# A change to a kernel

A Trainium2 kernel in raw Bass for eight cores. Each change is traced through the code before it is run; then its result is given, and at the end why.

## The inputs

From the reference program:

~~~python
D_MODEL = 1024
BATCH = 1
SEQ = 512
DEPTH = 2
ATT_HEADS = 8
ATT_KV_HEADS = 2
HEAD_DIM = 64
WINDOW = 128
ROT_DIM = HEAD_DIM // 4
ROPE_THETA = 500000.0
SGU_GROUPS = 8
SGU_GROUP_DIM = 64
CHUNK = 128
CONV_WIDTH = 3
CONV_DIM = D_MODEL
D_FF = 2816
PLE_DIM = 256
N_EVEN = (DEPTH + 1) // 2
N_ODD = DEPTH // 2
ALPHA = (2 * DEPTH) ** 0.25
BETA = (8 * DEPTH) ** -0.25
LN_EPS = 1e-5
Q_W = ATT_HEADS * HEAD_DIM
KV_W = ATT_KV_HEADS * HEAD_DIM
SGU_W = SGU_GROUPS * SGU_GROUP_DIM
AB_IN = Q_W + 2 * KV_W + 2 * SGU_W
AB_OUT = Q_W + SGU_W
kernel_name = "hybrid_gmlp_swa_shortconv_deepnorm"
_drawn_inputs = setup_inputs
def setup_inputs(seed: int = 0) -> dict:
    key = jax.random.key(seed)
    ks = jax.random.split(key, 24)
    nrm = jax.random.normal
    f32 = jnp.float32
    x = nrm(ks[0], (BATCH, SEQ, D_MODEL), f32)
    p = nrm(ks[1], (DEPTH, BATCH, SEQ, PLE_DIM), f32)
    offset = jax.random.randint(ks[2], (BATCH, 1), 0, 4096, dtype=jnp.int32)
    positions = offset + jnp.arange(SEQ, dtype=jnp.int32)[None, :]
    ln_g = 1.0 + 0.02 * nrm(ks[3], (DEPTH, 3, D_MODEL), f32)
    ln_b = 0.02 * nrm(ks[4], (DEPTH, 3, D_MODEL), f32)
    ffn_w_gate = nrm(ks[5], (DEPTH, 2, D_MODEL, D_FF), f32) * D_MODEL ** -0.5
    ffn_w_up = nrm(ks[6], (DEPTH, 2, D_MODEL, D_FF), f32) * D_MODEL ** -0.5
    ffn_w_down = nrm(ks[7], (DEPTH, 2, D_FF, D_MODEL), f32) * (D_FF ** -0.5 * BETA)
    ab_w_in = nrm(ks[8], (N_EVEN, D_MODEL, AB_IN), f32) * D_MODEL ** -0.5
    ab_sinks = nrm(ks[9], (N_EVEN, ATT_HEADS), f32)
    sgu_ln_g = 1.0 + 0.02 * nrm(ks[10], (N_EVEN, SGU_W), f32)
    sgu_ln_b = 0.02 * nrm(ks[11], (N_EVEN, SGU_W), f32)
    sgu_w_s = nrm(ks[12], (N_EVEN, SGU_GROUPS, CHUNK, CHUNK), f32) * CHUNK ** -0.5
    sgu_b_s = 1.0 + 0.1 * nrm(ks[13], (N_EVEN, SGU_GROUPS, CHUNK), f32)
    ab_w_out = nrm(ks[14], (N_EVEN, AB_OUT, D_MODEL), f32) * (AB_OUT ** -0.5 * BETA)
    sc_w_in = nrm(ks[15], (N_ODD, D_MODEL, 3 * CONV_DIM), f32) * D_MODEL ** -0.5
    sc_conv_w = nrm(ks[16], (N_ODD, CONV_WIDTH, CONV_DIM), f32) * CONV_WIDTH ** -0.5
    sc_w_out = nrm(ks[17], (N_ODD, CONV_DIM, D_MODEL), f32) * (CONV_DIM ** -0.5 * BETA)
    ple_w_proj = nrm(ks[18], (DEPTH, PLE_DIM, D_MODEL), f32) * PLE_DIM ** -0.5
    ple_w_gate = nrm(ks[19], (DEPTH, D_MODEL, D_MODEL), f32) * D_MODEL ** -0.5
    return {"x": x, "p": p, "positions": positions, "ln_g": ln_g, "ln_b": ln_b,
            "ffn_w_gate": ffn_w_gate, "ffn_w_up": ffn_w_up, "ffn_w_down": ffn_w_down,
            "ab_w_in": ab_w_in, "ab_sinks": ab_sinks, "sgu_ln_g": sgu_ln_g, "sgu_ln_b": sgu_ln_b,
            "sgu_w_s": sgu_w_s, "sgu_b_s": sgu_b_s, "ab_w_out": ab_w_out,
            "sc_w_in": sc_w_in, "sc_conv_w": sc_conv_w, "sc_w_out": sc_w_out,
            "ple_w_proj": ple_w_proj, "ple_w_gate": ple_w_gate}
def setup_inputs(seed=0):
    import zlib
    import numpy as np
    out = dict(_drawn_inputs(seed))
    spreads = {}
    factors = {'ab_sinks': 8.0, 'sgu_ln_g': 8.0, 'sgu_ln_b': 8.0, 'sgu_b_s': 3.789}
    for name, (base, spread) in spreads.items():
        noise = np.random.default_rng([zlib.crc32(name.encode()), seed]).standard_normal(out[name].shape)
        drawn = base * np.exp(spread * noise) if base else spread * noise
        out[name] = __import__('jax').numpy.asarray(drawn.astype(out[name].dtype))
    for name, factor in factors.items():
        out[name] = (out[name] * factor).astype(out[name].dtype)
    return out
~~~

## The kernel

This version passes the check below. Parts that the changes do not touch are left out, as marked.

~~~python
from contextlib import ExitStack
import concourse.bass as bass
import numpy as np
from concourse import mybir
F32 = mybir.dt.float32
F32R = mybir.dt.float32r
I32 = mybir.dt.int32
ALU = mybir.AluOpType
ACT = mybir.ActivationFunctionType
AX = mybir.AxisListType
P = 128
CORES = 8
SEQ = 512
OWN = SEQ // CORES
HALO = 2
MAIN = OWN + HALO
EARLY = 128
WIN = EARLY + MAIN
D = 1024
DT = D // P
HALF = 512
QUADS = 2
QUARTER = 256
PER = DT // QUADS
DEPTH = 2
D_FF = 2816
FT = D_FF // P
FJOBS = FT // 2
SLAB = 2048
RAW = 12
GROWN = 3
# ... lines 32 to 37 left out
GROUPS, GROUP_DIM = 8, 64
# ... lines 39 to 64 left out
    slot, after, load = [], [], []
# ... lines 66 to 83 left out
    return c1, c2, float(TWO_PI - c1 - c2)
def build_program(nc, weights, xT, pT, positions, ln_gb, sinks, sgu_gb, sgu_wT, sgu_b, conv_w,
                  consts, att_mask, sgu_mask, starts, outT):
# ... lines 87 to 93 stand in the diff
        return (PARTS[n] - 1) % RING
    ctx = ExitStack()
    with ctx:
        def sb(name, shape, dt=F32):
            return ctx.enter_context(nc.sbuf_tensor(name, shape, dt))
        def sem(name):
            return ctx.enter_context(nc.semaphore(name))
        w_hi = sb("w_hi", [P, RING, SLAB], F32R)
        w_lo, raw = [], []
        def padded(size):
            return (size + 31) // 32 * 32
        def add_slot(at):
            w_lo.append(nc.alloc_sbuf_tensor_at(f"w_lo{len(w_lo)}", [P, SLAB], F32R, offset=at))
            raw.append(nc.alloc_sbuf_tensor_at(f"raw{len(raw)}", [P, SLAB], F32, offset=at))
# ... lines 108 to 120 left out
        o_hi, o_lo = (nc.alloc_sbuf_tensor_at(f"o_{part}", [P, FT, MAIN], F32R, offset=at + i * main_size)
# ... lines 122 to 126 left out
        wide_low, wide = sb("wide_low", [P, 2, 2, WIN]), sb("wide", [P, 2, 2, WIN])
# ... lines 128 to 130 left out
        normed = {"E": nc.alloc_sbuf_tensor_at("normed_E", [P, D], F32, offset=normed_at), "M": sb("normed_M", [P, D])}
        low_rows = nc.alloc_sbuf_tensor_at("low_rows", [P, QUADS, HALF], F32R, offset=normed_at)
        stats6 = {g: sb(f"stats6_{g}", [P, 2, 6]) for g in "EM"}
        stats2 = {g: sb(f"stats2_{g}", [P, 2]) for g in "EM"}
        dev = {g: sb(f"dev_{g}", [P, 2]) for g in "EM"}
        shift = {g: sb(f"shift_{g}", [P, 1]) for g in "EM"}
# ... lines 137 to 148 left out
        spatial = {g: sb(f"spatial_{g}", [P, GROUPS, MAIN]) for g in "EM"}
        smask = {g: normed["E"][:, i * MAIN:(i + 1) * MAIN] for i, g in enumerate("EM")}
        sbias = sb("sbias", [P, GROUPS])
        ones = sb("ones", [P, 1])
        sgu_gain = sb("sgu_gain", [P, 2 * HALF])
# ... lines 154 to 159 left out
        kq = {"kE": normed["M"][:, 0:P], "kM": normed["M"][:, P:2 * P], "q": normed["M"][:, HALF:D]}
# ... lines 161 to 163 left out
        vz = {g: sb(f"vz_{g}", [P, KV, P]) for g in "EM"}
        probs = sb("probs", [P, KV, QT, WIN])
# ... lines 166 to 171 stand in the diff
        conv_c = probs[:, :, :, :].rearrange("p g j t -> p (g j t)")[:, 0:D]
        conv_cz, conv_b = sgu_gain, normed["M"]
        czT = sb("czT", [P, DT, HALO + MAIN])
        conv_y, conv_t = spatial["E"], spatial["M"]
        fold, whole = conv_c, conv_cz
        ple_s, ple_t = conv_c, conv_cz
        bank = [ctx.enter_context(nc.psum_tensor(f"bank{b}", [P, 512], F32)) for b in range(8)]
        loaded = [sem(f"loaded{s}") for s in range(RAW + GROWN)]
        hi_ready, lo_ready, slab_used = sem("hi_ready"), sem("lo_ready"), sem("slab_used")
# ... lines 181 to 186 left out
        ident_ready, spatial_ready = sem("ident_ready"), sem("spatial_ready")
# ... lines 188 to 190 left out
        xT_ready = {g: [sem(f"xT_ready_{g}{h}") for h in range(QUADS)] for g in "EM"}
        x_hi_ready = {g: [sem(f"x_hi_ready_{g}{h}") for h in range(QUADS)] for g in "EM"}
        x_lo_ready = {g: [sem(f"x_lo_ready_{g}{h}") for h in range(QUADS)] for g in "EM"}
# ... lines 194 to 202 left out
        var_ready = {g: sem(f"var_ready_{g}") for g in "EM"}
        std_ready = {g: sem(f"std_ready_{g}") for g in "EM"}
        shift_ready = {g: sem(f"shift_ready_{g}") for g in "EM"}
        normed_ready = {g: [sem(f"normed_ready_{g}{h}") for h in range(QUADS)] for g in "EM"}
        x_turned = {g: sem(f"x_turned_{g}") for g in "EM"}
# ... lines 208 to 214 left out
        probs_turned, probsT_E, probsT_M, pv_done = (sem(n) for n in ("probs_turned", "probsT_E", "probsT_M", "pv_done"))
        gelu_v, sgu_var, sgu_std, sgu_scale = (sem(n) for n in ("gelu_v", "sgu_var", "sgu_std", "sgu_scale"))
# ... lines 217 to 223 stand in the diff
        up_copied, up_whole = sem("up_copied"), sem("up_whole")
        gate_copied, gate_whole = sem("gate_copied"), sem("gate_whole")
        sig_ready, ple_ready, ple_turned = sem("sig_ready"), sem("ple_ready"), sem("ple_turned")
        TOK = {"E": EARLY, "M": MAIN, "O": OWN}
        AT = {"E": 0, "M": EARLY, "O": EARLY + HALO}
# ... lines 229 to 231 left out
        FIRST_DOWN_BANKS, DOWN_BANKS = {"E": (4, 5), "M": (6, 7)}, {"M": (1, 3), "O": (3, 5)}
        FIRST_X_BANKS, X_BANKS = {"E": (0, 0, 1), "M": (2, 1, 3)}, {"M": (7, 6, 2), "O": (7, 7, 2)}
# ... lines 234 to 240 stand in the diff
        PT_BANKS, PV_BANK, MIX_BANK, SGUT_BANK = {"E": (0, 2), "M": (4, 6)}, 0, 1, 2
        TILE_BANKS, BLOCKS = (0, 1), SLAB // P
        def last_slab_of(d):
            return FIRST["down", 0, 0] + (FT * (d + 1) - 1) // BLOCKS
# ... lines 245 to 250 left out
        def groups_of(layer, half):
            return "EM" if (layer, half) == (0, 0) else "M"
        def x_banks(layer, half):
            return FIRST_X_BANKS if (layer, half) == (0, 0) else X_BANKS
        def down_banks(layer, half):
# ... lines 256 to 262 stand in the diff
        def quad(buf, h, g):
            return buf[:, h * PER:(h + 1) * PER, AT[g]:AT[g] + TOK[g]]
        def high_cols(g):
            return slice(AT[g], AT[g] + TOK[g]) if g != "O" else slice(0, OWN)
# ... lines 267 to 270 left out
        def inner_quad(buf, h):
            return buf[:, h * PER:(h + 1) * PER, :]
        def main_parts(k, g):
            return o_hi[:, k, :], o_lo[:, k, :]
        def tiles(b, n, width, at=0):
            return bank[b][:, at:at + n * width].rearrange("p (k t) -> p k t", k=n)
# ... lines 277 to 288 left out
        def _(sp):
            sp.dma_start(x[:, :, :], xT).then_inc(x_loaded, 16)
            for n in range(2):
                sp.dma_start(raw[SLOT[n]][:, :], weights[n]).then_inc(loaded[SLOT[n]], 16)
            for n in range(2, N_SLABS):
                if n >= RAW:
                    sp.wait_ge(slab_used, SLOT_AFTER[n])
                sp.dma_start(raw[SLOT[n]][:, :], weights[n]).then_inc(loaded[SLOT[n]], 16)
# ... lines 297 to 311 left out
            sp.wait_ge(out_stored, 16 * QUADS)
        N_CONST, N_MIXER = 8, 6
        @block.gpsimd
        def _(pool):
# ... lines 316 to 321 left out
            nc.gpsimd.memset(ones[:, :], 1.0).then_inc(ones_ready, 1)
            pool.wait_ge(mixer_loaded, 16 * N_MIXER)
            for g in "EM":
                n = TOK[g]
                nc.gpsimd.tensor_tensor(spatial[g][0:n, :, :], spatial[g][0:n, :, :],
                                        smask[g][0:n, :].unsqueeze(1).broadcast_to([n, GROUPS, MAIN]),
                                        ALU.mult).then_inc(spatial_ready, 1)
        @block.scalar
        def _(act):
            done, warmed = [0], [0]
            def split_to(last):
                for n in range(done[0], min(last + 1, N_SLABS)):
                    done[0] = n + 1
                    if n in DIRECT:
                        continue
                    act.wait_ge(loaded[SLOT[n]], 16 * SLOT_LOAD[n])
                    if PARTS[n] > RING:
                        act.wait_ge(slab_used, SPLIT[PARTS[n] - 1 - RING] + 1)
                    nc.scalar.activation(w_hi[:, ring(n), :], raw[SLOT[n]][:, :], ACT.Copy).then_inc(hi_ready, 1)
# ... lines 341 to 346 left out
            for h in range(QUADS):
                k = slice(h * PER, (h + 1) * PER)
                nc.scalar.activation(x_hi[:, k, :], x[:, k, :], ACT.Copy).then_inc(first_hi, 1)
            act.wait_ge(loaded[0], 16)
            for h in range(QUADS):
                for i in (2 * h, 2 * h + 1):
                    c = slice(i * PIECE, (i + 1) * PIECE)
                    nc.scalar.activation(w_hi[:, 0, c], raw[0][:, c],
                                         ACT.Copy).then_inc(head_hi if i < HEAD - 1 else hi_ready, 1)
            act.wait_ge(loaded[1], 16)
            for half, signal in enumerate((second_hi, hi_ready)):
                c = slice(half * SLAB // 2, (half + 1) * SLAB // 2)
                nc.scalar.activation(w_hi[:, 1, c], raw[1][:, c], ACT.Copy).then_inc(signal, 1)
            done[0] = 2
            def setup():
                act.wait_ge(const_loaded, 16 * N_CONST)
                act.wait_ge(setup_ready, 5)
                nc.scalar.activation(ident_r[:, :], ident, ACT.Copy).then_inc(ident_ready, 1)
                nc.scalar.activation(p_hi[:, :], p_raw[:, :], ACT.Copy).then_inc(p_hi_ready, 1)
# ... lines 366 to 372 left out
            def first_ffn():
                def inner_high(f):
                    act.wait_ge(wide_ready, f + 1)
                    nc.scalar.activation(first_o_hi[:, f, :], wide[:, f % 2, 0, :], ACT.Copy).then_inc(wide_hi, 1)
                split_to(2)
                for f in range(FT):
# ... lines 379 to 382 left out
                    for i, (done_signal, b) in enumerate(zip((gate_done, slab_used), WIDE_BANKS[f % 2])):
# ... lines 384 to 386 left out
                        nc.scalar.activation(wide_low[:, f % 2, i, :], bank[b][:, WIN:2 * WIN],
                                             ACT.Copy).then_inc(wide_copied, 1)
# ... lines 389 to 394 left out
                for d in range(DT):
# ... lines 396 to 399 left out
                    nc.scalar.activation(wide_low[:, d % 2, 0, :], bank[TILE_BANKS[d % 2]][:, WIN:2 * WIN],
                                         ACT.Copy).then_inc(tile_copied, 1)
                warm(ACT.Sqrt)
            def ffn(layer, half):
                n0, count = FIRST["up", layer, half], FJOBS * (2 * layer + half - 1)
                def inner_high(j):
                    act.wait_ge(inner_turned, count + j + 1)
                    dst, _, src = inner_places(layer, half, j)
                    nc.scalar.activation(dst, src, ACT.Copy).then_inc(inner_hi, 1)
                for j in range(FJOBS):
                    last = n0 + 2 * j + 1
                    split_to(last + 2)
                    act.wait_ge(slab_used, last + 1)
# ... lines 413 to 422 left out
            def packed_ffn(layer, half):
                n0, count = FIRST["up", layer, half], FJOBS * (2 * layer + half - 1)
                def copy_low(j):
                    act.wait_ge(slab_used, n0 + 2 * j + 2)
                    nc.scalar.activation(low_rows[:, 0, :], bank[PACKED_UP_BANK[j % 3]][:, :], ACT.Copy).then_inc(up_copied, 1)
# ... lines 428 to 433 left out
                def inner_high(j):
                    act.wait_ge(inner_turned, count + j + 1)
                    dst, _, src = inner_places(layer, half, j)
                    nc.scalar.activation(dst, src, ACT.Copy).then_inc(inner_hi, 1)
# ... lines 438 to 450 left out
            def deviation(g, i):
                act.wait_ge(var_ready[g], i + 1)
                nc.scalar.activation(dev[g][0:TOK[g], 0:1], stats2[g][0:TOK[g], 1:2], ACT.Sqrt,
                                     bias=eps[0:TOK[g], 1:2]).then_inc(std_ready[g], 1)
# ... lines 455 to 459 left out
            def refresh(g, i, h, r, banks):
                act.wait_ge(x_turned[g], h + 1 if g == "E" else 3 * i + 3)
# ... lines 462 to 467 left out
                nc.scalar.activation(x_high(slice(h * PER, (h + 1) * PER), g), quad(x, h, g), ACT.Copy).then_inc(x_hi_ready[g][h], 1)
            def norm(layer, which, last, banks, next_func):
# ... lines 470 to 472 left out
                if g == "O":
                    for h, (signal, count) in enumerate(((half_summed, i + 1), (slab_used, last + 1))):
                        act.wait_ge(signal, count)
                        nc.scalar.activation(fold[0:OWN, h * HALF:(h + 1) * HALF], bank[banks[g][h]][OWN:2 * OWN, :],
                                             ACT.Copy).then_inc(low_copied, 1)
# ... lines 478 to 485 left out
                if (layer, which) == (0, 0):
                    split_to(last + 3)
                    deviation("E", i)
                    act.wait_ge(spatial_ready, 2)
# ... lines 490 to 494 left out
            def attention_mixer():
                kv, sv_first, su_rest, out = (FIRST[n, 0] for n in ("kv", "sv", "su_rest", "mix_out"))
                act.wait_ge(setup_ready, 5)
                for i, g in enumerate("ME"):
                    split_to(sv_first + i)
                    act.wait_ge(*((main_kv_done, 1) if g == "M" else (slab_used, kv + 1)))
                    for head in range(KV):
                        c = slice(head * HEAD_DIM, (head + 1) * HEAD_DIM)
                        nc.scalar.activation(vz[g][0:TOK[g], head, c], bank[KV_BANKS[g]][0:TOK[g], P + c.start:P + c.stop],
                                             ACT.Copy).then_inc(vz_ready, 1)
                split_to(su_rest)
                act.wait_ge(q_turned, 1)
                nc.scalar.activation(qT[:, :, :], tiles(QT_BANK, QT, MAIN), ACT.Copy).then_inc(qT_ready, 1)
                act.wait_ge(k_turned, 1)
                act.wait_ge(kz_cleared, 1)
                for head in range(KV):
                    rows = slice(head * HEAD_DIM, (head + 1) * HEAD_DIM)
                    nc.scalar.activation(kz[rows, head, :], bank[KT_BANK][rows, 0:WIN], ACT.Copy).then_inc(kz_ready, 1)
# ... lines 513 to 524 left out
                act.wait_ge(slab_used, su_rest)
# ... lines 526 to 528 left out
                act.wait_ge(slab_used, su_rest + 1)
                nc.scalar.activation(su[0:MAIN, :], bank[SU_BANK][0:MAIN, :], ACT.Gelu_apprx_tanh).then_inc(gelu_u, 1)
                for g in range(KV):
                    act.wait_ge(probs_turned, g + 1)
                    nc.scalar.activation(probsT["E"][:, g, :], bank[PT_BANKS["E"][g]][:, 0:QT * MAIN],
                                         ACT.Copy).then_inc(probsT_E, 1)
                warm(ACT.Sqrt)
                for i, g in enumerate("EM"):
                    n = TOK[g]
# ... lines 538 to 540 left out
                def scale_v(i, g):
                    n = TOK[g]
                    act.wait_ge(sgu_scale, i + 1)
                    nc.scalar.activation(sv[g][0:n, :], sv[g][0:n, :], ACT.Identity, scale=dev[g][0:n, 1:2],
                                         bias=shift[g][0:n, :]).then_inc(v_scaled, 1)
# ... lines 546 to 552 stand in the diff
                split_to(out + 3)
            def conv_mixer():
                n0, out = FIRST["conv_in", 1], FIRST["mix_out", 1]
                def copy_out(dst, h, b, last, signal):
                    act.wait_ge(slab_used, last + 1)
                    nc.scalar.activation(dst[0:MAIN, h * HALF:(h + 1) * HALF], bank[b][0:MAIN, :],
                                         ACT.Copy).then_inc(signal, 1)
                def turned_product(h):
                    act.wait_ge(cz_turned, h + 1)
                    nc.scalar.activation(czT[:, h * PER:(h + 1) * PER, HALO:HALO + MAIN], tiles((7, 2)[h], PER, MAIN),
                                         ACT.Copy).then_inc(czT_ready, 1)
                def high(h):
                    act.wait_ge(conv_ready, h + 1)
                    k = slice(h * PER, (h + 1) * PER)
                    nc.scalar.activation(pack_hi[:, k, :], conv_y[:, k, HALO:MAIN], ACT.Copy).then_inc(conv_hi, 1)
# ... lines 568 to 582 left out
            def embedding(layer):
                n0, n, packed = FIRST["ple_gate", layer], TOK[PLE_GROUP[layer]], PLE_GROUP[layer] == "O"
                for h in range(QUADS):
                    split_to(n0 + 2 * h + 3)
                    act.wait_ge(slab_used, n0 + 2 * h + 2)
                    if packed:
                        nc.scalar.activation(low_rows[:, h, :], bank[GATE_BANKS[h]][:, :], ACT.Copy).then_inc(gate_copied, 1)
# ... lines 590 to 605 left out
        def _(dve):
            done, chain = [0], [0]
            def link(ins):
                chain[0] += 1
                ins.then_inc(dve_chain, 1)
                dve.wait_ge(dve_chain, chain[0])
            def split_to(last):
                for n in range(done[0], min(last + 1, N_SLABS)):
                    done[0] = n + 1
                    if n in DIRECT:
                        continue
                    dve.wait_ge(hi_ready, PARTS[n])
                    s = ring(n)
                    nc.vector.tensor_tensor(w_lo[SLOT[n]][:, :], raw[SLOT[n]][:, :], w_hi[:, s, :].bitcast(F32),
                                            ALU.subtract).then_inc(lo_ready, 1)
            def low(dst, whole, high, signal):
                nc.vector.tensor_tensor(dst, whole, high.bitcast(F32), ALU.subtract).then_inc(signal, 1)
# ... lines 623 to 653 left out
            def reduce_by(parts):
                for part, c in parts:
                    link(nc.vector.scalar_tensor_tensor(out=a, in0=part, scalar=-c, in1=a, op0=ALU.mult, op1=ALU.add))
            def coarse_angles():
                link(nc.vector.tensor_tensor(lo, t, hi, ALU.subtract))
# ... lines 659 to 661 left out
            def table_angles():
                pi = float(np.float32(3.1415925))
                link(nc.vector.tensor_scalar(a, a, pi, -pi, ALU.min, ALU.max))
                link(nc.vector.scalar_tensor_tensor(out=t, in0=a, scalar=-1.0, in1=a, op0=ALU.mult, op1=ALU.max))
                nc.vector.tensor_scalar(t, t, -1.0, float(np.pi / 2), ALU.mult, ALU.add).then_inc(angle_ready, 1)
            def parameter_parts():
                link(nc.vector.tensor_scalar(nsink[:, :], nsink[:, :], -1.0, None, ALU.mult))
                dve.wait_ge(p_hi_ready, 1)
                low(p_lo[:, :], p_raw[:, :], p_hi[:, :], p_lo_ready)
            def gate_rest():
# ... lines 672 to 678 stand in the diff
            def first_ffn():
                def inner_low(f):
                    dve.wait_ge(wide_hi, f + 1)
                    low(first_o_lo[:, f, :], wide[:, f % 2, 0, :], first_o_hi[:, f, :], wide_lo)
                preparations = (angles, whole_turns, coarse_angles, reduced_angles, table_angles, parameter_parts)
                for f in range(FT):
                    if f >= 2:
                        dve.wait_ge(wide_lo, f - 1)
                    for i, b in enumerate(WIDE_BANKS[f % 2]):
                        dve.wait_ge(wide_copied, 2 * f + i + 1)
                        nc.vector.tensor_tensor(wide[:, f % 2, i, :], bank[b][:, 0:WIN], wide_low[:, f % 2, i, :],
                                                ALU.add).then_inc(wide_summed, 1)
# ... lines 691 to 698 stand in the diff
                    dve.wait_ge(wide_silu, f + 1)
                    nc.vector.scalar_tensor_tensor(out=wide[:, f % 2, 0, :], in0=wide[:, f % 2, 0, :], scalar=FFN_SCALE,
# ... lines 701 to 703 left out
                for d in range(DT):
# ... lines 705 to 708 left out
                    nc.vector.tensor_tensor(wide[:, d % 2, 0, :], bank[TILE_BANKS[d % 2]][:, 0:WIN], wide_low[:, d % 2, 0, :],
                                            ALU.add).then_inc(tile_whole, 1)
            def ffn(layer, half):
                n0, count = FIRST["up", layer, half], FJOBS * (2 * layer + half - 1)
                def inner_low(j):
                    dve.wait_ge(inner_hi, count + j + 1)
                    high, dst, src = inner_places(layer, half, j)
                    low(dst, src, high, inner_lo)
# ... lines 717 to 767 left out
                nc.vector.tensor_copy(quad(x_hi, h, "M"), quad(x, h, "M")).then_inc(x_hi_ready["M"][h], steps)
                dve.wait_ge(x_hi_ready["M"][h], steps * r)
                nc.vector.tensor_tensor(quad(x_lo, h, "M"), quad(x, h, "M"), quad(x_hi, h, "M").bitcast(F32),
                                        ALU.subtract).then_inc(x_lo_ready["M"][h], steps)
            def sum_statistics(g, banks, h):
                return statistics(g, [(h, sums(g, banks, h))])
            def norm(layer, which, last, banks):
# ... lines 775 to 778 left out
                def whole_sums(h):
                    if g == "O":
                        dve.wait_ge(low_copied, QUADS * PACKED.index((layer, which)) + h + 1)
# ... lines 782 to 785 left out
                    else:
                        dve.wait_ge(*((main_summed, 1) if first else (slab_used, last + 1)))
# ... lines 788 to 808 left out
                if g == "O":
                    normalise(0, HALF).then_inc(normed_ready[g][0], 2)
# ... lines 811 to 832 left out
                low(x_low(k, g), quad(x, 1, g), x_high(k, g), x_lo_ready[g][1])
                if first:
                    dve.wait_ge(early_summed, 1)
                    sum_statistics("E", banks, 0)
                    link(sum_statistics("E", banks, 1))
                    aggregate("E", QUADS, var_ready["E"])
                    dve.wait_ge(std_ready["E"], 1)
                    scale_and_shift("E", shift_ready["E"])
                    split_to(last + 4)
# ... lines 842 to 847 stand in the diff
                s, d = (t.rearrange("p (h e) -> p h e", h=heads) for t in (src, dst))
                c, sn = (t[0:n, "EM".index(g), :].unsqueeze(1).broadcast_to([n, heads, ROT]) for t in (cos, sin))
                t = rot_tmp[0:n, 0:heads, :]
# ... lines 851 to 853 left out
                link(nc.vector.tensor_tensor(d[:, :, 0:ROT], s[:, :, 0:ROT], c, ALU.mult))
                ins = nc.vector.tensor_tensor(d[:, :, 0:ROT], d[:, :, 0:ROT], t, ALU.add)
                ins.then_inc(signal, 1)
            def attention_mixer():
                q, sv_first, su_rest, out = (FIRST[n, 0] for n in ("q", "sv", "su_rest", "mix_out"))
                dve.wait_ge(table_ready, 4)
                dve.wait_ge(slab_used, q + 2)
                rotate(kq["q"][0:MAIN, :], bank[Q_BANK][0:MAIN, :], "M", HEADS, q_rotated)
                split_to(FIRST["kv", 0])
# ... lines 863 to 872 left out
                def mask_and_max(b):
                    h, pair = slice(2 * KV * b, 2 * KV * (b + 1)), probs[0:m, :, 2 * b:2 * b + 2, :]
                    for j in (2 * b, 2 * b + 1):
                        dve.wait_ge(scores_done, j + 1)
                        ins = nc.vector.scalar_tensor_tensor(
# ... lines 878 to 889 left out
                link(nc.vector.tensor_tensor(sm[0:m, 4, :], sm[0:m, 2, :], sm[0:m, 3, :], ALU.add))
                link(nc.vector.reciprocal(sm[0:m, 4, :], sm[0:m, 4, :]))
                link(nc.vector.tensor_scalar(sm[0:m, 4, :], sm[0:m, 4, :], MIX_SCALE, None, ALU.mult))
                for g in range(KV):
                    scale = sm[0:m, 4, :].rearrange("p (j g) -> p j g", g=KV)[:, :, g:g + 1]
                    nc.vector.tensor_tensor(probs[0:m, g, :, :], probs[0:m, g, :, :],
                                            scale.broadcast_to([m, QT, WIN]), ALU.mult).then_inc(probs_ready, 1)
                dve.wait_ge(gelu_v, 1)
                link(statistics("E", [(0, sv["E"][:, :])]))
                aggregate("E", 1, sgu_var)
                for g in range(KV):
                    dve.wait_ge(probs_turned, g + 1)
                    nc.vector.tensor_copy(probsT["M"][0:m, g, :],
                                          bank[PT_BANKS["M"][g]][0:m, 0:QT * MAIN]).then_inc(probsT_M, 1)
                dve.wait_ge(gelu_v, 2)
                link(statistics("M", [(0, sv["M"][0:m, :])]))
                aggregate("M", 1, sgu_var)
# ... lines 907 to 920 stand in the diff
                split_to(out + 2)
                dve.wait_ge(sguT_hi, 1)
                low(inner_quad(o_lo, 1), tiles(SGUT_BANK, PER, MAIN), inner_quad(o_hi, 1), sguT_lo)
                split_to(out + 3)
            def conv_mixer():
                n0, out, m = FIRST["conv_in", 1], FIRST["mix_out", 1], MAIN
                def gated(h):
                    c = slice(h * HALF, (h + 1) * HALF)
                    dve.wait_ge(c_ready, h + 1)
                    dve.wait_ge(slab_used, n0 + 4 * h + 4)
# ... lines 931 to 965 left out
            def embedding(layer):
                n0, r, g = FIRST["ple_gate", layer], X_OF["ple", layer], PLE_GROUP[layer]
                n = TOK[g]
                for h in range(QUADS):
                    c = slice(h * HALF, (h + 1) * HALF)
                    split_to(n0 + 3 + (h if g == "O" else 2 * h))
                    dve.wait_ge(sig_ready, QUADS * layer + h + 1)
                    nc.vector.tensor_tensor(ple_t[0:n, c], ple_s[0:n, c], bank[PLE_BANKS[layer][h]][0:n, :],
                                            ALU.mult).then_inc(ple_ready, 1)
                    dve.wait_ge(ple_turned, QUADS * layer + h + 1)
# ... lines 976 to 988 left out
        def _(pe):
# ... lines 990 to 993 left out
            def direct_slab(n, b, refresh, late):
                pe.wait_ge(loaded[SLOT[n]], 16 * SLOT_LOAD[n])
                for k in range(PER):
                    pe.wait_ge(xT_ready["M"][0], 4 * refresh - 3 + k)
                    last = nc.tensor.matmul(bank[b][0:MAIN, :], cols(x, k, "M"), raw[SLOT[n]][:, k * HALF:(k + 1) * HALF],
                                            start=k == 0, stop=False)
# ... lines 1000 to 1020 left out
            def x_job(n, banks, refresh=None, between=None, late=(None, None)):
                for s in range(QUADS):
# ... lines 1023 to 1026 left out
                    last.then_inc(slab_used, 1)
# ... lines 1028 to 1035 left out
            def out_slab(n, d, slabs, banks, groups, parts, done=slab_used, start=True):
                pe.wait_ge(lo_ready, PARTS[n])
                def product(kk, h, g):
                    k, c = 2 * d + kk, slice(kk * D + h * HALF, kk * D + (h + 1) * HALF)
                    return three_passes(bank[banks[g][h]][0:TOK[g], :], *parts(k, g), n, c,
                                        start and k == 0, k == 2 * slabs - 1)
                if d < slabs - 1 or "M" not in groups:
                    for kk in range(2):
                        for g in groups:
                            for h in range(QUADS):
                                last = product(kk, h, g)
                else:
                    for h in range(QUADS):
                        for kk in range(2):
                            last = product(kk, h, "M")
                        if h == 0:
                            last.then_inc(half_summed, 1)
                if done is not None:
                    last.then_inc(done, 1)
# ... lines 1055 to 1064 left out
            def packed_x_slab(n, s, b, refresh=None):
# ... lines 1066 to 1076 left out
                last.then_inc(slab_used, 1)
# ... lines 1078 to 1085 left out
            def packed_slab(n, d, slabs, banks):
                pe.wait_ge(lo_ready, PARTS[n])
                for h in range(QUADS):
                    for kk in range(2):
                        k, c = 2 * d + kk, slice(kk * D + h * HALF, kk * D + (h + 1) * HALF)
# ... lines 1091 to 1093 left out
                last.then_inc(slab_used, 1)
            def turn(out, src, n, width=P):
                return nc.tensor.transpose(out, src, ident[0:n, 0:n])
            def down(layer, half, ready, between):
                n0, banks = FIRST["down", layer, half], DOWN_BANKS
                for d in range(FT // 2):
                    ready(d)
                    out_slab(n0 + d, d, FT // 2, banks, "M", main_parts)
                    if d == 0:
# ... lines 1103 to 1108 stand in the diff
                    pe.wait_ge(tile_whole, d + 1)
                    h, c = d // PER, slice((d % PER) * P, (d % PER + 1) * P)
                    for g, signal in (("M", half_summed if d == PER - 1 else main_summed), ("E", early_summed)):
                        last = nc.tensor.transpose(bank[FIRST_DOWN_BANKS[g][h]][0:TOK[g], c],
                                                   wide[:, d % 2, 0, AT[g]:AT[g] + TOK[g]], ident)
                        if d == DT - 1 or (d == PER - 1 and g == "M"):
                            last.then_inc(signal, 1)
                        elif g == "E":
# ... lines 1117 to 1119 left out
                for b in range(DT * FT):
# ... lines 1121 to 1134 left out
                    last = nc.tensor.matmul(out[:, 0:WIN], w_lo[SLOT[n]][:, c], first_o_hi[:, k, :], start=False, stop=k == FT - 1)
                    if k == FT - 1:
                        last.then_inc(tile_done, 1)
                        if b % BLOCKS == BLOCKS - 1:
                            pe.wait_ge(tile_done, d + 1)
                            pe.sem_inc(slab_used, 1)
                    elif b % BLOCKS == BLOCKS - 1:
# ... lines 1142 to 1160 stand in the diff
                    nc.tensor.matmul(bank[IDLE_BANK][:, 0:WIN], kz[:, 0, 0:P], kz[:, 1, :], start=True, stop=True)
                for f in range(FT):
                    if f > 1:
# ... lines 1164 to 1166 left out
                    for i, b in enumerate(WIDE_BANKS[f % 2]):
                        for k in range(DT):
# ... lines 1169 to 1178 left out
                            c = slice((2 * k + i) * P, (2 * k + i + 1) * P)
                            nc.tensor.matmul(bank[b][:, 0:2 * WIN], w_hi[:, f % RING, c],
                                             x_parts[:, k, :, :].rearrange("p s t -> p (s t)"), start=(k == 0), stop=False)
# ... lines 1182 to 1189 stand in the diff
                def turn_inner(j):
                    pe.wait_ge(inner_ready, count + j + 1)
                    if j >= 1:
                        pe.wait_ge(inner_lo, count + j)
                    for kk in range(2):
                        last = turn(bank[TURN_BANK][:, kk * MAIN:(kk + 1) * MAIN],
                                    inner[0:MAIN, j % 2, kk * P:(kk + 1) * P], MAIN)
# ... lines 1197 to 1204 left out
            def packed_ffn(layer, half, refresh):
                n0, down0, count = FIRST["up", layer, half], FIRST["down", layer, half], FJOBS * (2 * layer + half - 1)
# ... lines 1207 to 1235 left out
            def keep_warm(products, b=IDLE_BANK):
                for _ in range(products):
                    nc.tensor.matmul(bank[b][:, 0:DEPTH * PLE_T * MAIN], ident_r[:, :], p_hi[:, :], start=True, stop=True)
            def turn_x(g, i, banks, between=None):
                n = TOK[g]
                for p in range(PER):
                    h = p // 2
                    pe.wait_ge(normed_ready[g][h], 1 if g == "E" else 2 * i + 1 + p if h == 0 else i + 1)
# ... lines 1244 to 1249 left out
            def norm(layer, which, between=None):
                pe.wait_ge(p_hi_ready, 1)
                keep_warm(BEFORE_TURN[layer, which])
                if (layer, which) in PACKED:
                    turn_x("O", 3 * layer + which, X_BANKS)
                    keep_warm(AFTER_TURN)
                else:
                    turn_x("M", 3 * layer + which, X_BANKS, between or (lambda: keep_warm(BETWEEN_TURNS)))
            def attention_mixer():
                q, su_first, kv, sv_first, su_rest, out = (FIRST[n, 0] for n in ("q", "su", "kv", "sv", "su_rest", "mix_out"))
                m, r = MAIN, X_OF[0, 0]
                x_job(q, {"M": Q_BANK}, r)
                turn_x("E", 0, FIRST_X_BANKS)
                x_slab(su_first, 0, {"M": SU_BANK}, "M").then_inc(slab_used, 1)
                x_slab(kv, 0, KV_BANKS, "M", 2 * P).then_inc(main_kv_done, 1)
                x_slab(kv, 0, KV_BANKS, "E", 2 * P, r).then_inc(slab_used, 1)
                x_slab(sv_first, 0, SV_BANKS, "E")
                pe.wait_ge(q_rotated, 1)
                for j in range(QT):
                    last = turn(bank[QT_BANK][:, j * m:(j + 1) * m], kq["q"][0:m, j * P:(j + 1) * P], m)
                last.then_inc(q_turned, 1)
# ... lines 1271 to 1276 stand in the diff
                for j in range(QT):
                    for g in range(KV):
# ... lines 1279 to 1281 left out
                for g in "EM":
                    last = x_slab(sv_first + 1, 1, SV_BANKS, g)
                last.then_inc(slab_used, 1)
                x_slab(su_rest, 1, {"M": SU_BANK}, "M").then_inc(slab_used, 1)
                for g in range(KV):
                    pe.wait_ge(probs_ready, g + 1)
                    for j in range(QT):
                        c = slice(j * m, (j + 1) * m)
                        turn(bank[PT_BANKS["E"][g]][:, c], probs[0:m, g, j, 0:EARLY], m)
                        last = turn(bank[PT_BANKS["M"][g]][0:m, c], probs[0:m, g, j, EARLY:WIN], m)
                    last.then_inc(probs_turned, 1)
                banks = {"M": OUT_BANKS[0]}
# ... lines 1294 to 1297 left out
                for g in range(KV):
                    for grp in "EM":
                        n = TOK[grp]
                        last = nc.tensor.matmul(bank[PV_BANK][:, 0:QT * m], vz[grp][0:n, g, :], probsT[grp][0:n, g, :],
                                                start=(g == 0 and grp == "E"), stop=(g == KV - 1 and grp == "M"))
                last.then_inc(pv_done, 1)
                for i, g in enumerate("EM"):
                    n = TOK[g]
                    pe.wait_ge(v_scaled, i + 1)
                    for grp in range(GROUPS):
                        c = slice(grp * GROUP_DIM, (grp + 1) * GROUP_DIM)
                        last = nc.tensor.matmul(bank[MIX_BANK][0:m, c], spatial[g][0:n, grp, :], sv[g][0:n, c],
                                                start=(g == "E" and grp == 0), stop=(g == "M" and grp == GROUPS - 1))
                last.then_inc(mixed_done, 1)
                pe.wait_ge(attT_lo, 1)
                out_slab(out, 0, 4, banks, "M", main_parts, start=False)
                pe.wait_ge(sgu_ready, 1)
# ... lines 1315 to 1321 stand in the diff
            def conv_mixer():
                n0, out, m = FIRST["conv_in", 1], FIRST["mix_out", 1], MAIN
                def turn_cz(h):
# ... lines 1325 to 1349 left out
            def embedding_products(layer, parts):
# ... lines 1351 to 1357 left out
                if (PLE_T - 1, QUADS - 1) in parts:
                    last.then_inc(slab_used, 1)
            def embedding(layer):
                n0, g = FIRST["ple_gate", layer], PLE_GROUP[layer]
                m = TOK[g]
                def turn_added(h):
                    pe.wait_ge(ple_ready, QUADS * layer + h + 1)
# ... lines 1365 to 1501 left out
~~~

## The check

Each version is built for the chip and then run in the instruction-level simulator with its race detector on. The run must end, and the outputs must be finite and agree with the reference within bounds. A version can fail by a data race, a semaphore race, a deadlock, NaN or inf, wrong values, a read of memory that it has not written, or a refusal by the build. The simulator fills memory that was never written with NaN and refuses most reads of bytes that still belong to an earlier tile. The race detector takes semaphore waits and drains, with what follows from them, as order. Queue order serves between TensorE's matmuls and transposes, except in the row-tile case below; on another engine it does not order a compute instruction's write after an earlier compute instruction's read, whatever the distance. It also counts as data races, when nothing orders them, two engines on one PSUM bank and 32-partition quadrant, reads included; two matmuls from different row tiles of one tiling mode into one bank and quadrant; and two Pool instructions in which different Q7 cores both read or both write the same 16 partitions, the cores being counted from each operand's start partition. A wait on an engine's compute instruction covers its earlier compute instructions. Most reads of SBUF or PSUM bytes last written under another tensor's name are refused, padding included.

## Change 1, to the kernel above

~~~diff
--- before.py
+++ after.py
@@ -87,7 +87,8 @@
     FIRST, N_SLABS = plan_slabs()
     GROWN_AT = FIRST["down", 0, 0] + FT // 2
     SLOT, SLOT_AFTER, SLOT_LOAD = plan_slots(N_SLABS, GROWN_AT)
-    DIRECT = {FIRST["q", 0], FIRST["up", 0, 1], FIRST["ple_gate", 0], FIRST["up", 1, 0], FIRST["conv_in", 1]}
+    DIRECT = {FIRST["q", 0], FIRST["up", 0, 1], FIRST["ple_gate", 0], FIRST["up", 1, 0], FIRST["conv_in", 1],
+              FIRST["mix_out", 0] + 1}
     SPLIT = [n for n in range(N_SLABS) if n not in DIRECT]
     PARTS = [sum(m <= n for m in SPLIT) for n in range(N_SLABS)]
     def ring(n):
@@ -166,6 +167,7 @@
         probsT = {g: t[:, :, :, :].rearrange("p a b t -> p (a b t)")[:, 0:KV * QT * MAIN].rearrange("p (g t) -> p g t", g=KV)
                   for g, t in zip("EM", (wide_low, wide))}
         sm = sb("sm", [P, 5, HEADS])
+        att_whole = wide_low[:, :, :, :].rearrange("p a b t -> p (a b t)")[:, 0:2 * MAIN].rearrange("p (j t) -> p j t", j=2)
         sv = {g: normed["E"][:, i * HALF:(i + 1) * HALF] for i, g in enumerate("EM")}
         gain, rest = sgu_gain[:, 0:HALF], sgu_gain[:, HALF:2 * HALF]
         su, mixed = (normed["M"][:, i * HALF:(i + 1) * HALF] for i in range(2))
@@ -217,7 +219,8 @@
         v_scaled, gelu_u = sem("v_scaled"), sem("gelu_u")
         ones_ready, rows_summed, rest_ready = sem("ones_ready"), sem("rows_summed"), sem("rest_ready")
         mixed_done, sgu_ready, sgu_turned = sem("mixed_done"), sem("sgu_ready"), sem("sgu_turned")
-        sguT_hi, sguT_lo, attT_hi, attT_lo = (sem(n) for n in ("sguT_hi", "sguT_lo", "attT_hi", "attT_lo"))
+        sguT_hi, sguT_lo, attT_hi, attT_lo, att_ready = (sem(n) for n in ("sguT_hi", "sguT_lo", "attT_hi", "attT_lo",
+                                                                           "att_ready"))
         c_ready, cz_ready, cz_turned, czT_ready = (sem(n) for n in ("c_ready", "cz_ready", "cz_turned", "czT_ready"))
         b_ready, b_turned, conv_ready, conv_hi, conv_lo = (sem(n) for n in ("b_ready", "b_turned", "conv_ready",
                                                                            "conv_hi", "conv_lo"))
@@ -234,7 +237,7 @@
         ADDED_BANKS = (7, 2)
         OUT_BANKS = ((3, 5), (3, 4))
         PLE_BANKS, GATE_BANKS = ((4, 5), (4, 1)), (0, 6)
-        ROWS_BANK, ROWS_AT = 4, 16
+        ROWS_BANK, ROWS_AT = 3, HALF - GROUPS
         PLE_GROUP = ("M", "O")
         Q_BANK, SU_BANK, KV_BANKS, SV_BANKS = 6, 7, {"E": 4, "M": 2}, {"E": 5, "M": 3}
         KT_BANK, QT_BANK, SCORE_BANK = 1, 0, (0, 2, 4, 6)
@@ -256,7 +259,7 @@
             return FIRST_DOWN_BANKS if (layer, half) == (0, 0) else DOWN_BANKS
         IDLE_BANK, BETWEEN_TURNS, AFTER_TURN, WARM_START = 0, 3, 14, 26
         BEFORE_TURN = {(0, 1): 19, (0, 2): 1, (1, 0): 19, (1, 1): 38, (1, 2): 20}
-        FIRST_BEFORE_TURN, FIRST_IDLE_BANK = 20, 0
+        FIRST_BEFORE_TURN, FIRST_IDLE_BANK = 3, 0
         PIECE = SLAB // HEAD
         def cols(buf, k, g):
             return buf[:, k, AT[g]:AT[g] + TOK[g]]
@@ -546,7 +549,8 @@
                 scale_v(0, "E")
                 scale_v(1, "M")
                 act.wait_ge(pv_done, 1)
-                nc.scalar.activation(inner_quad(o_hi, 0), tiles(PV_BANK, PER, MAIN), ACT.Copy).then_inc(attT_hi, 1)
+                nc.scalar.activation(att_whole, tiles(PV_BANK, 2, MAIN, 2 * MAIN), ACT.Copy).then_inc(att_ready, 1)
+                nc.scalar.activation(o_hi[:, 0:2, :], tiles(PV_BANK, 2, MAIN), ACT.Copy).then_inc(attT_hi, 1)
                 split_to(out + 2)
                 act.wait_ge(sgu_turned, 1)
                 nc.scalar.activation(inner_quad(o_hi, 1), tiles(SGUT_BANK, PER, MAIN), ACT.Copy).then_inc(sguT_hi, 1)
@@ -672,7 +676,7 @@
                 m = MAIN
                 rest3 = rest[0:m, :].rearrange("p (g e) -> p g e", g=GROUPS)
                 dve.wait_ge(rows_summed, 1)
-                link(nc.vector.tensor_tensor(rest3, rest3, bank[ROWS_BANK][0:m, 0:GROUPS].unsqueeze(2).broadcast_to([m, GROUPS, GROUP_DIM]),
+                link(nc.vector.tensor_tensor(rest3, rest3, bank[ROWS_BANK][0:m, ROWS_AT:HALF].unsqueeze(2).broadcast_to([m, GROUPS, GROUP_DIM]),
                                              ALU.mult))
                 nc.vector.tensor_tensor(rest3, rest3, sbias[0:m, :].unsqueeze(2).broadcast_to([m, GROUPS, GROUP_DIM]),
                                         ALU.add).then_inc(rest_ready, 1)
@@ -691,8 +695,6 @@
                     split_to(max(f + 2, 3))
                     if 7 <= f < 7 + len(preparations):
                         preparations[f - 7]()
-                    if f == ROWS_AT + 1:
-                        gate_rest()
                     if f > 0:
                         inner_low(f - 1)
                     dve.wait_ge(wide_summed, 2 * f + 2)
@@ -842,6 +844,8 @@
                     for h in range(QUADS):
                         dve.wait_ge(x_hi_ready["E"][h], r)
                         low(quad(x_lo, h, "E"), quad(x, h, "E"), quad(x_hi, h, "E"), x_lo_ready["E"][h])
+                        if h == 0:
+                            gate_rest()
                 split_to(last + (2 if g == "O" else 3))
             def rotate(dst, src, g, heads, signal):
                 n = TOK[g]
@@ -907,14 +911,13 @@
                 for i, g in enumerate("EM"):
                     dve.wait_ge(sgu_std, i + 1)
                     scale_and_shift(g, sgu_scale)
-                split_to(out + 1)
-                dve.wait_ge(attT_hi, 1)
-                low(inner_quad(o_lo, 0), tiles(PV_BANK, PER, MAIN), inner_quad(o_hi, 0), attT_lo)
                 dve.wait_ge(gelu_u, 1)
                 dve.wait_ge(rest_ready, 1)
                 u, own = su[0:m, :], mixed[0:m, :]
                 nc.vector.scalar_tensor_tensor(out=own, in0=u, scalar=MIX_SCALE, in1=gain[0:m, :], op0=ALU.mult, op1=ALU.mult)
                 link(nc.vector.scalar_tensor_tensor(out=u, in0=u, scalar=MIX_SCALE, in1=rest[0:m, :], op0=ALU.mult, op1=ALU.mult))
+                dve.wait_ge(attT_hi, 1)
+                low(o_lo[:, 0:2, :], tiles(PV_BANK, 2, MAIN), o_hi[:, 0:2, :], attT_lo)
                 dve.wait_ge(mixed_done, 1)
                 link(nc.vector.tensor_tensor(own, own, bank[MIX_BANK][0:m, :], ALU.mult))
                 nc.vector.tensor_tensor(own, own, u, ALU.add).then_inc(sgu_ready, 1)
@@ -1103,6 +1106,14 @@
                         add_x(banks, "M")
                     if d == 1:
                         between()
+            def row_sums(groups):
+                for grp in groups:
+                    for g in "EM":
+                        n = TOK[g]
+                        last = nc.tensor.matmul(bank[ROWS_BANK][0:MAIN, ROWS_AT + grp:ROWS_AT + grp + 1], spatial[g][0:n, grp, :],
+                                                ones[0:n, :], start=(g == "E"), stop=(g == "M"))
+                    if grp == GROUPS - 1:
+                        last.then_inc(rows_summed, 1)
             def first_down():
                 n0 = FIRST["down", 0, 0]
                 def turn_tile(d):
@@ -1142,19 +1153,15 @@
                         last.then_inc(slab_used, 1)
                     if d > 0 and k == 5:
                         turn_tile(d - 1)
+                pe.wait_ge(ones_ready, 1)
+                pe.wait_ge(spatial_ready, 2)
+                row_sums(range(GROUPS // 2))
                 turn_tile(DT - 1)
                 pe.wait_ge(p_hi_ready, 1)
-                keep_warm(FIRST_BEFORE_TURN, FIRST_IDLE_BANK)
+                for grp in range(GROUPS // 2, GROUPS):
+                    keep_warm(FIRST_BEFORE_TURN, FIRST_IDLE_BANK)
+                    row_sums((grp,))
                 turn_x("M", 0, FIRST_X_BANKS, lambda: keep_warm(BETWEEN_TURNS, FIRST_IDLE_BANK))
-            def row_sums():
-                pe.wait_ge(ones_ready, 1)
-                pe.wait_ge(spatial_ready, 2)
-                for grp in range(GROUPS):
-                    for g in "EM":
-                        n = TOK[g]
-                        last = nc.tensor.matmul(bank[ROWS_BANK][0:MAIN, grp:grp + 1], spatial[g][0:n, grp, :], ones[0:n, :],
-                                                start=(g == "E"), stop=(g == "M"))
-                last.then_inc(rows_summed, 1)
             def first_ffn():
                 pe.wait_ge(kz_cleared, 1)
                 for _ in range(WARM_START):
@@ -1182,8 +1189,6 @@
                             last = nc.tensor.matmul(bank[b][:, 0:WIN], w_lo[SLOT[f]][:, c], x_hi[:, k, :],
                                                     start=False, stop=(k == DT - 1))
                         last.then_inc(slab_used if i else gate_done, 1)
-                    if f == ROWS_AT:
-                        row_sums()
                 first_down()
             def ffn(layer, half, refresh, late=None):
                 n0, count = FIRST["up", layer, half], FJOBS * (2 * layer + half - 1)
@@ -1271,6 +1276,7 @@
                 pe.wait_ge(k_rotated, 2)
                 turn(bank[KT_BANK][:, 0:EARLY], kq["kE"][:, :], EARLY)
                 turn(bank[KT_BANK][:, EARLY:WIN], kq["kM"][0:m, :], m).then_inc(k_turned, 1)
+                pe.wait_ge(rest_ready, 1)
                 x_slab(sv_first, 0, SV_BANKS, "M").then_inc(slab_used, 1)
                 pe.wait_ge(kz_ready, KV)
                 pe.wait_ge(qT_ready, 1)
@@ -1315,7 +1321,13 @@
                 for j in range(PER):
                     last = turn(bank[SGUT_BANK][:, j * m:(j + 1) * m], mixed[0:m, j * P:(j + 1) * P], m)
                 last.then_inc(sgu_turned, 1)
-                out_slab(out + 1, 1, 4, banks, "M", main_parts, start=False)
+                pe.wait_ge(att_ready, 1)
+                pe.wait_ge(loaded[SLOT[out + 1]], 16 * SLOT_LOAD[out + 1])
+                for kk in range(2):
+                    for h in range(QUADS):
+                        last = nc.tensor.matmul(bank[OUT_BANKS[0][h]][0:m, :], att_whole[:, kk, :],
+                                                raw[SLOT[out + 1]][:, kk * D + h * HALF:kk * D + (h + 1) * HALF], start=False, stop=False)
+                last.then_inc(slab_used, 1)
                 pe.wait_ge(sguT_lo, 1)
                 for d in (2, 3):
                     out_slab(out + d, d, 4, banks, "M", main_parts, start=False)
~~~

### Trace

1. Hunks in order:
   - `DIRECT` gains `FIRST["mix_out", 0] + 1` (slab out+1), so `SPLIT`, `PARTS` and `ring` shift from there on.
   - `att_whole`: a [128, 2, 66] view of `wide_low`.
   - New semaphore `att_ready`.
   - `ROWS_BANK, ROWS_AT`: bank 3, column 504 (was bank 4, columns 0 to 7, at trip f=16).
   - `FIRST_BEFORE_TURN`: 20 to 3.
   - ACT: copies PV columns 132:264 to `att_whole` and 0:132 to `o_hi[:, 0:2, :]`.
   - `gate_rest` reads columns 504:512 and moves from first_ffn to the first norm.
   - DVE attention: `split_to(out + 1)` goes; the `attT_lo` subtraction moves below the two `u` products and shrinks to k=0,1.
   - PE: `row_sums(groups)` moves to the end of first_down; a `rest_ready` wait precedes sv M; slab out+1 is multiplied directly.

2. Slab out+1 indexing. `out_slab(out + 1, 1, 4, ...)` used k = 2·1+kk = 2,3 and weight columns kk·1024 + h·512. The new matmuls take `att_whole[:, kk, :]` with the same columns. `tiles(PV_BANK, 2, MAIN, 2 * MAIN)` is columns 132:264, j=2 and 3 of the 264 that PV writes. Output is [66, 512] in banks 3 and 5, `start=False`; d=2,3 continue the group and d=3 still stops it. The operand values agree.

3. Operand legality. `att_whole` is F32 because `sb` defaults to F32; `raw` is F32. Both are in SBUF with 128 partitions. The printed direct_slab already forms F32 × F32 matmuls with `x` and `raw`, so the same kind is used.

4. Who writes the bytes of `att_whole` before PE reads them? `probsT["E"]` is 2·4·66 = 528 floats of `wide_low`, overlapping the new 132. ACT writes after `act.wait_ge(pv_done, 1)`, and `pv_done` is on the last PV matmul, which follows every read of probsT. PE then has `pe.wait_ge(att_ready, 1)`. The tensor name is `wide_low` throughout, so name tracking holds too. Printed code writes `wide_low` only in first_ffn, its down stage and attention.

5. Raw slot. PE waits `loaded[SLOT[out + 1]]` at 16·SLOT_LOAD. Both split_to functions `continue` on DIRECT, so w_lo, which sits at the same address, is never written over this raw slab. The last matmul increments `slab_used` once, as out_slab did, and the slot's next DMA waits on `slab_used`. The `plan_slots` arguments do not change.

6. Does removing DVE `split_to(out + 1)` starve PE of slab out? PE's `out_slab(out, 0, ...)` waits `lo_ready >= PARTS[out]`. Any split of it not made in left-out lines now comes in `split_to(out + 2)`, after `sgu_ready`. Up to there DVE needs `gelu_u`, `rest_ready`, `attT_hi` and `mixed_done`. PE issues `mixed_done` before it waits `attT_lo` or out's low part, and ACT gives `attT_hi` after `pv_done`. DVE then splits out, skips out+1 and splits out+2. ACT reaches hi of out+2 before its `sgu_turned` wait, needing `slab_used` only for an earlier SPLIT entry: out at the latest, which PE releases once DVE has split it. No cycle forms.

7. Ring counts. hi and lo are incremented once per non-direct slab on both engines, and consumers use `PARTS[n]` and `ring(n)`. They shift together.

8. PV bank 0 has two readers. ACT reads it for `att_whole`, then for `o_hi`. DVE waits `attT_hi`, on the second copy, and that wait covers the earlier copy. No ACT/DVE conflict. `o_hi`/`o_lo` k=2,3 are no longer written, and none of d=0 (k=0,1), d=2,3 (k=4..7) reads them here.

9. DVE reorder. The `link` on the second `u` product waits for the chain, covering the `own` product before the later multiply. The moved subtraction touches only bank 0, o_hi and o_lo. PE waits `attT_lo` before slab out.

10. row_sums. For each grp, E starts and M accumulates at column 504+grp, output [66, 1]. A start clears bank bits but not data, as the Trainium skill's PSUM page states, and each group's pair is adjacent, so groups 0..3 survive 4..7 and the keep_warm products (bank 0). The last M matmul of grp 7 carries `rows_summed`. `ones_ready` and `spatial_ready` waits moved along.

11. Was bank 3 free when row_sums starts? The lines defining WIDE_BANKS are left out. If bank 3 is one of them, its final use is f=21. DVE's sums of f=21 precede the inner parts k=21 that the down products consume, and those sums wait on ACT's copies. TILE_BANKS are 0,1 and the turns go to 4..7. Keep_warm on bank 0 follows turn_tile(6) and (7), as before.

12. Can anything destroy columns 504:512 before gate_rest? `FIRST_X_BANKS["M"]` is (2, 1, 3), so turn_x M may write bank 3. Four turns of 66 columns reach 264 at most; even seven reach 462. Eight would be 528 and overrun the bank. Data at 504 stays.

13. Does gate_rest collide on bank 3? It follows `dve.wait_ge(x_hi_ready["E"][h], r)` for h=0, which needs ACT's E refresh, which needs PE's turn_x E, issued after turn_x M. Hence PE's earlier bank 3 writes are finished. An ACT read of bank 3 for the M refresh is finished too if DVE's M `low` on quad 1 waits for ACT's high part; that wait is left out. Between turn_x E and the new wait PE writes banks 7, 2, 4, 5, 0 and 1. sv M (bank 3) stands behind `pe.wait_ge(rest_ready, 1)`, and ACT's read of it follows.

14. Does that wait deadlock? gate_rest needs `rows_summed`, incremented before turn_x M, and the E refresh, fed before this wait. DVE then supplies low E h=1, which kv E and sv E need. Progress holds.

15. Waits lost with the old gate_rest: DVE's indirect order after Pool's mask work, which reads `normed["E"]`. ACT has `act.wait_ge(spatial_ready, 2)` after the E deviation, and PE now waits spatial before turn_x. `rest` remains ordered through `rows_summed`, since Pool waits `mixer_loaded`.

16. Weighing: no fault was reached. The riskiest new access is DVE's read of bank 3 at 504:512, closed against PE by the `rest_ready` wait and from the other side by `x_hi_ready["E"]`. The residual doubt lies in left-out bank 3 uses during the first norm. The forecast is a pass.

Verdict before the run: it passes the check (chance of passing: 82 in 100).

### Result

The version passed the check. It also gave the right result on a Trainium2 chip.

## Why change 1 passed

A near version failed with a data race:

~~~text
PsumBankConflict: PSUM bank conflict (core 0): DVE READ(bank0) and the earlier Activation READ(bank0) both use PSUM bank 0, partitions 0-31, and nothing orders them: the earlier instruction is Activation instruction #200 and engine DVE is only synchronized with Activation instructions through #199.
Prior Instruction I-879 : ACT Activation out=[dt.float32@wide_low_set:[[776, 128], [1, 132]]] in=[dt.float32@bank0_set+132:[[512, 128], [1, 132]], 0, 1, 0] func=ActivationFunctionType.Copy  update:S[att_ready]++1
[cut]
~~~

From that version to this one:

~~~diff
--- before.py
+++ after.py
@@ -550,6 +550,6 @@
                 scale_v(1, "M")
                 act.wait_ge(pv_done, 1)
+                nc.scalar.activation(att_whole, tiles(PV_BANK, 2, MAIN, 2 * MAIN), ACT.Copy).then_inc(att_ready, 1)
                 nc.scalar.activation(o_hi[:, 0:2, :], tiles(PV_BANK, 2, MAIN), ACT.Copy).then_inc(attT_hi, 1)
-                nc.scalar.activation(att_whole, tiles(PV_BANK, 2, MAIN, 2 * MAIN), ACT.Copy).then_inc(att_ready, 1)
                 split_to(out + 2)
                 act.wait_ge(sgu_turned, 1)
~~~

The place where it could most easily have broken is PSUM bank 0, where the attention product is now read by two engines in three accesses. ACT copies columns 132:264 into `att_whole`, then columns 0:132 into `o_hi[:, 0:2, :]`. DVE subtracts using `tiles(PV_BANK, 2, MAIN)`, columns 0:132, after `dve.wait_ge(attT_hi, 1)`. Disjoint columns do not help. The check counts two engines on one bank and 32-partition quadrant as a race, reads included, and the Trainium skill's PSUM page reports `PSUM_COLLISION` for a ScalarE read against a VectorE read on trn2.

What keeps it right is that the `att_whole` copy is issued before the copy carrying `.then_inc(attT_hi, 1)`. By the check's rule, a wait on an engine's compute instruction covers its earlier compute instructions, so the DVE wait covers both copies.

The near version had the two copies the other way round. Its message names Activation #200, the copy from `bank0_set+132` with `S[att_ready]++1`, and says DVE was synchronized only through #199. That #199 is likely the `o_hi` copy. DVE waits for `attT_hi` and never, in the printed lines, for `att_ready`, which only PE waits for. The near version on a chip: not run.

The trace in hindsight. Step 8 decided it: "that wait covers the earlier copy" is exactly what the near version lost. Recounted: 4·66 = 264 PV columns, 2·4·66 = 528 floats of `probsT["E"]`, `HALF - GROUPS` = 504, k = 4..7 for d = 2, 3.

Steps 11 and 13 rested on left-out lines: `WIDE_BANKS`, and the order of ACT's M refresh before DVE's read of bank 3. Steps 6 and 12 also leaned on unseen text, the earlier splits with `RING` and the body of `turn_x`. The passing run settles these for the checker, and the right result on the chip showed no harm in that run.

To carry over. When a change adds a second read of a PSUM bank on one engine, check that the semaphore another engine waits for before touching that bank and quadrant sits on the last of those reads or on a later compute instruction of that engine, or that another wait or an explicit drain covers that read, even where all accesses are reads of disjoint columns.
